# A change to a kernel

A Trainium2 kernel in raw Bass. Each change is traced through the code before it is run; then its result is given, and at the end why.

## The inputs

From the reference program:

~~~python
D_MODEL = 1024
BATCH = 1
SEQ = 512
DEPTH = 2
DEC_BATCH = 8
DEC_SEQ = 8
PAST_LEN = 4096
PAGE_SIZE = 128
HEAD_DIM = 64
RET_WIDTH = D_MODEL // 4
NSA_WIDTH = D_MODEL // 2
GDN_WIDTH = D_MODEL - RET_WIDTH - NSA_WIDTH
MIX_WIDTH = RET_WIDTH + NSA_WIDTH + GDN_WIDTH
RET_HEADS = RET_WIDTH // HEAD_DIM
NSA_HEADS = NSA_WIDTH // HEAD_DIM
NSA_KV_HEADS = 2
NSA_GROUP = NSA_HEADS // NSA_KV_HEADS
GDN_HEADS = GDN_WIDTH // HEAD_DIM
CMP_BLOCK = 32
CMP_STRIDE = 16
SEL_BLOCK = 64
N_SELECT = 16
WINDOW = 512
RET_CHUNK = 64
GDN_CHUNK = 64
CONV_WIDTH = 4
SEL_QBLK = 32
WIN_QBLK = 128
ROPE_THETA = 10000.0
EPS = 1e-6
N_CACHE_SLOTS = 4
PROJ_WIDTH = sum(w for _, w in PROJ_SPLITS)
kernel_name = 'hymba_retention_nsa_gdn_step'
_drawn_inputs = setup_inputs
def setup_inputs(seed: int = 0) -> dict:
    key = jax.random.key(seed)
    ks = jax.random.split(key, 24)
    n_pages = PAST_LEN // PAGE_SIZE
    n_used = DEC_BATCH * n_pages
    n_phys = (5 * n_used + 3) // 4
    win_buf = min(WINDOW, PAST_LEN)
    nrm = lambda k, shape, s: jax.random.normal(k, shape, jnp.float32) * s
    dt = jnp.exp(jax.random.uniform(ks[16], (DEPTH, GDN_HEADS), jnp.float32, math.log(1e-3), math.log(1e-1)))
    return {
        'x_prompt': nrm(ks[0], (BATCH, SEQ, D_MODEL), 1.0),
        'x_sample': nrm(ks[1], (DEC_BATCH, DEC_SEQ, D_MODEL), 1.0),
        'cache_nsa_kv': nrm(ks[2], (DEPTH, n_phys, PAGE_SIZE, N_CACHE_SLOTS, NSA_KV_HEADS, HEAD_DIM), 1.0),
        'page_table': jax.random.permutation(ks[3], n_phys)[:n_used].reshape(DEC_BATCH, n_pages).astype(jnp.int32),
        'state_nsa_win': nrm(ks[4], (DEPTH, DEC_BATCH, win_buf, 2, NSA_KV_HEADS, HEAD_DIM), 1.0),
        'state_ret': nrm(ks[5], (DEPTH, DEC_BATCH, RET_HEADS, HEAD_DIM, HEAD_DIM), 0.5),
        'state_gdn': nrm(ks[6], (DEPTH, DEC_BATCH, GDN_HEADS, HEAD_DIM, HEAD_DIM), 0.1),
        'state_gdn_conv': nrm(ks[7], (DEPTH, DEC_BATCH, CONV_WIDTH - 1, 3 * GDN_WIDTH), 1.0),
        'w_in': nrm(ks[8], (DEPTH, D_MODEL, PROJ_WIDTH), D_MODEL ** -0.5),
        'w_out': nrm(ks[9], (DEPTH, MIX_WIDTH, D_MODEL), MIX_WIDTH ** -0.5),
        'norm_pre': 1.0 + nrm(ks[10], (DEPTH, D_MODEL), 0.02),
        'norm_post': 1.0 + nrm(ks[11], (DEPTH, D_MODEL), 0.02),
        'ret_gn': 1.0 + nrm(ks[12], (DEPTH, RET_WIDTH), 0.02),
        'gdn_norm': 1.0 + nrm(ks[13], (DEPTH, HEAD_DIM), 0.02),
        'gdn_conv': nrm(ks[14], (DEPTH, CONV_WIDTH, 3 * GDN_WIDTH), CONV_WIDTH ** -0.5),
        'gdn_a_log': jnp.log(jax.random.uniform(ks[15], (DEPTH, GDN_HEADS), jnp.float32, 1.0, 16.0)),
        'gdn_dt_bias': dt + jnp.log(-jnp.expm1(-dt)),
        'cmp_w1': nrm(ks[17], (DEPTH, 2, CMP_BLOCK, HEAD_DIM, HEAD_DIM), (CMP_BLOCK * HEAD_DIM) ** -0.5),
        'cmp_b1': nrm(ks[18], (DEPTH, 2, HEAD_DIM), 0.02),
        'cmp_w2': nrm(ks[19], (DEPTH, 2, HEAD_DIM, HEAD_DIM), HEAD_DIM ** -0.5),
    }
def setup_inputs(seed=0):
    import zlib
    import numpy as np
    out = dict(_drawn_inputs(seed))
    spreads = {}
    factors = {'ret_gn': 12.797, 'gdn_norm': 13.052, 'cmp_b1': 37.23, 'cache_nsa_kv': 5.13}
    for name, (base, spread) in spreads.items():
        noise = np.random.default_rng([zlib.crc32(name.encode()), seed]).standard_normal(out[name].shape)
        drawn = base * np.exp(spread * noise) if base else spread * noise
        out[name] = __import__('jax').numpy.asarray(drawn.astype(out[name].dtype))
    for name, factor in factors.items():
        out[name] = (out[name] * factor).astype(out[name].dtype)
    return out
~~~

## The kernel

This version passes the check below. Parts that the changes do not touch are left out, as marked.

~~~python
import concourse.bass as bass
from concourse import mybir
from contextlib import ExitStack, contextmanager
import numpy as np
F32 = mybir.dt.float32
BF16 = mybir.dt.bfloat16
I32 = mybir.dt.int32
ALU = mybir.AluOpType
ACT = mybir.ActivationFunctionType
AX = mybir.AxisListType
D = 1024
SEQ = 512
DEPTH = 2
NB, NT = 8, 8
PAST = 4096
HD = 64
H4 = 4
NH, G, R = 8, 2, 4
WIN = 512
P = 128
KD = D // P
NTILE = 5
ROWS = [P, P, P, P, NB * NT]
# ... lines 24 to 34 left out
PAIRS = 2
GT = PAST // (P * PAIRS)
# ... lines 37 to 40 left out
COLS = NH * NT
NKEYG = 2 * GT + 1
def constants():
# ... lines 44 to 75 left out
    last = [P, NT]
# ... lines 77 to 97 left out
def bf_constants():
# ... lines 99 to 102 left out
    cm = np.zeros((P, 4, 32))
# ... lines 104 to 116 left out
def layout(c):
    at, out = 0, {}
# ... lines 119 to 122 left out
class Steps:
    def __init__(self, sem, names):
        self.sem, self.names, self.at = sem, list(names), {n: i + 1 for i, n in enumerate(names)}
        assert len(self.at) == len(self.names)
        self.next = 0
    def done(self, eng, name, ins):
        assert self.next < len(self.names) and self.names[self.next] == name, (name, self.names[self.next:self.next + 2])
        self.next += 1
        return ins.then_inc(self.sem, 1)
    def link(self, eng, name, ins):
        self.done(eng, name, ins)
        eng.wait_ge(self.sem, self.next)
    def wait(self, eng, name):
        eng.wait_ge(self.sem, self.at[name])
def b_(ap, axis, shape):
    return ap.unsqueeze(axis).broadcast_to(shape)
def build(nc, A, O):
    es = ExitStack()
    used = []
    def sb(scope, name, shape, dt=F32):
        used.append(name)
        name = name if used.count(name) == 1 else f"{name}_{used.count(name)}"
        return scope.enter_context(nc.sbuf_tensor(name, shape, dt))
    @contextmanager
    def stage(sems):
        with ExitStack() as st:
            got = [st.enter_context(nc.semaphore(n)) for n in sems]
            with nc.Block() as block:
                yield block, got
            for s in got:
                nc.gpsimd.sem_clear(s)
            nc.all_engine_barrier()
# ... lines 155 to 158 left out
    with es:
        X = sb(es, "X", [P, NTILE, D])
        MIX = sb(es, "MIX", [P, NTILE, D])
        CF = sb(es, "CF", [P, cn])
        CB = sb(es, "CB", [P, bn], BF16)
        US = sb(es, "US", [P, PROJ])
        QRS = sb(es, "QRS", [P, 2, NH * HD])
        ones = sb(es, "ones", [P, P])
# ... lines 167 to 182 left out
        ident = cf('ident')
        bank = [es.enter_context(nc.psum_tensor(f"bank{i}", [P, 512], F32)) for i in range(8)]
        def bk(i, a=None):
            ap = bank[i][:, :]
            return ap if a is None else ap.rearrange("p (a b) -> p a b", a=a)
# ... lines 188 to 231 left out
def project(nc, A, O, l, scope, sb, stage, v, U, Y, g_log):
    X, ident, bk, MIX = v['X'], v['ident'], v['bk'], v['MIX']
# ... lines 234 to 236 left out
    NC, RING = len(chunks), 4
    hT = sb(scope, "hT", [P, KD, 4 * P + 64])
    W = sb(scope, "W", [P, RING, 2, 512])
    ss = sb(scope, "ss", [P, NTILE])
# ... lines 241 to 252 left out
    XP, XC = A['conv_p'], A['conv_s']
# ... lines 254 to 256 left out
    with stage(["gain", "act_s", "dve_s", "pe_s", "w_used", "proj_done", "e_act", "e_dve", "par", "raw", "shift", "rot", "outs"] +
               [f"w{i}" for i in range(RING)]) as \
            (block, (gain, act_s, dve_s, pe_s, w_used, proj_done, e_act, e_dve, par, raw, shift, rot, outs, *wsem)):
        act = Steps(act_s, [f"{n}{t}" for t in every for n in ("sq", "rt")] + ["al"] + [f"gg{t}" for t in every] + [f"bt{t}" for t in every] +
                    ["ab", "ex", "ln"] + [f"ys{t}" for t in every] + [f"gt{t}" for t in every] + [f"ng{t}" for t in every] + ["sq"] +
                    [f"rg{t}" for t in every])
# ... lines 263 to 267 left out
        wv = A['w_in'][l].rearrange("(k p) c -> p k c", p=P)
# ... lines 269 to 289 left out
        def _(e):
# ... lines 291 to 297 left out
            def shifted(t):
                if t:
                    dve.wait(e, f"c3a{t-1}")
                for k in range(1, 4):
                    src = XP[3 - k + t * P:3 - k + (t + 1) * P, :] if t < 4 else XC[:, 3 - k:3 - k + NT, :]
# ... lines 303 to 325 left out
            for t in every:
                have(e, C_RAW - 1, t)
                have(e, C_RAW, t)
                e.dma_start(XP[3 + t * P:3 + (t + 1) * P, :] if t < 4 else XC[:, 3:3 + NT, :], U[t][:, GQKV:GQKV + CW]).then_inc(raw, 16)
# ... lines 330 to 342 left out
            e.dma_start(O['conv_prompt'][l, 0], XP[SEQ:SEQ + 3, :]).then_inc(outs, 16)
            e.dma_start(O['conv_sample'][l], XC[:, NT:NT + 3, :]).then_inc(outs, 16)
            e.dma_start(O['win_sample'][l].rearrange("b s a g d -> b s (a g d)")[:, 0:WIN - NT, :],
                        A['state_nsa_win'][l].rearrange("b s a g d -> b s (a g d)")[:, NT:WIN, :]).then_inc(outs, 16)
# ... lines 347 to 356 left out
            e.wait_ge(outs, 16 * (3 + 2 * NTILE))
            e.wait_ge(rot, 64)
        @block.scalar
        def _(e):
            for t in every:
                n = ROWS[t]
                x = xn[0:n, t % 2, :]
                if t >= 2:
                    pe.wait(e, f"T{t-2}")
# ... lines 366 to 399 left out
        def _(e):
# ... lines 401 to 403 left out
            e.wait_ge(gain, 16)
            for t in every:
                n = ROWS[t]
                act.wait(e, f"rt{t}")
                dve.link(e, f"rs{t}", nc.vector.reciprocal(ss[0:n, t:t + 1], ss[0:n, t:t + 1]))
                dve.done(e, f"xn{t}", nc.vector.tensor_scalar(xn[0:n, t % 2, :], X[0:n, t, :], ss[0:n, t:t + 1], None, ALU.mult))
                pe.wait(e, f"T{t}")
# ... lines 411 to 415 left out
            def rope(nm, t, src, dst, s, w):
                n, m = ROWS[t], w // 32
                co, si = cos[0:n, t, :], sin[0:n, t, :]
                A1 = ta[0:n, 0:s * w].rearrange("p (s m c) -> p s m c", s=s, m=m)
# ... lines 420 to 464 left out
            act.wait(e, "sq")
# ... lines 466 to 530 left out
def load_states(e, S, src, loaded, l):
    for h in range(H4):
        hp, o = h // 2, (h % 2) * HD
        e.dma_start(S[o:o + HD, :, hp, o:o + HD], src[l].rearrange("b h d e -> h d b e")[h]).then_inc(loaded, 16)
def retention(nc, A, O, l, scope, sb, stage, v, U):
# ... lines 536 to 543 left out
    S = sb(scope, "S", [P, 2, P])
# ... lines 545 to 551 left out
    bk, cf, ident, MIX = v['bk'], v['cf'], v['ident'], v['MIX']
    dn = ["z1", "z2"]
    pn = []
# ... lines 555 to 566 left out
    with stage(["dve_s", "act_s", "pe_s", "loaded", "gl", "outs"]) as (block, (dve_s, act_s, pe_s, loaded, gl, outs)):
# ... lines 568 to 571 left out
        def _(e):
# ... lines 573 to 576 left out
            for h in range(H4):
                hp, o = h // 2, (h % 2) * HD
                e.dma_start(O['ret_sample'][l].rearrange("b h d e -> h d b e")[h], SS[o:o + HD, :, hp, o:o + HD]).then_inc(outs, 16)
            dve.wait(e, "s13")
            for h in range(H4):
                hp, o = h // 2, (h % 2) * HD
                e.dma_start(O['ret_prompt'][l, 0, h], S[o:o + HD, hp, o:o + HD]).then_inc(outs, 16)
            e.wait_ge(outs, 2 * H4 * 16)
# ... lines 585 to 641 left out
        def _(e):
# ... lines 643 to 647 left out
            for what, i, t in ORDER:
                u, n, k = U[t], ROWS[t], int(t == 4)
                QK, ATT, KDc = QK_[:, i % 2], ATT_[:, i % 2], KDc_[:, i % 2]
                if what == "front":
                    pe.wait(e, f"T{t}")
# ... lines 653 to 684 left out
                act.wait(e, f"sq{t}")
# ... lines 686 to 696 left out
def delta(nc, A, O, l, scope, sb, stage, v, U, Y, g_log):
    PAIR = [(0, 1), (2, 3), (4,)]
    LEVELS = [7, 7, 3]
    ready = lambda t: [("ready0", t), ("ready1", t)]
# ... lines 701 to 722 left out
    S = sb(scope, "S", [P, 2, P])
    SS = sb(scope, "SS", [P, NB, 2, P])
    VN = sb(scope, "VN", [P, 256])
# ... lines 726 to 729 left out
    bk, cf, ident, MIX = v['bk'], v['cf'], v['ident'], v['MIX']
    heads = lambda t, i: U[t][:, i * 512:(i + 1) * 512].rearrange("p (h c) -> p h c", c=P)
    TT_, ATT_, NTt_ = ([heads(t, i) for t in range(NTILE)] for i in range(3))
    dn, pn, an = ["z1", "z2", "z3"], [], []
# ... lines 734 to 772 left out
    with stage(["dve_s", "act_s", "pe_s", "loaded", "gl", "outs"]) as (block, (dve_s, act_s, pe_s, loaded, gl, outs)):
# ... lines 774 to 776 left out
        def _(e):
# ... lines 778 to 781 left out
            for kv in range(2):
                for half in range(2):
                    for r in range(PAIRS):
                        e.dma_start(W1[r * HD:(r + 1) * HD, kv, :, half * HD:(half + 1) * HD],
                                    A['cmp_w1'][l, kv].rearrange("(h s r) d e -> h r d s e", h=2, r=PAIRS)[half, r]).then_inc(outs, 16)
                for g in range(G):
                    e.dma_start(W2[:, kv, g, g * HD:(g + 1) * HD], A['cmp_w2'][l, kv]).then_inc(outs, 16)
            e.dma_start(v['B1'][:, :], A['cmp_b1'][l].rearrange("k e -> e k"), allow_slow_non_contiguous=True).then_inc(outs, 16)
            dve.wait(e, "s13")
            for h in range(H4):
                hp, o = h // 2, (h % 2) * HD
                e.dma_start(O['gdn_prompt'][l, 0, h], S[o:o + HD, hp, o:o + HD]).then_inc(outs, 16)
            dve.wait(e, "ss3s")
            for h in range(H4):
                hp, o = h // 2, (h % 2) * HD
                e.dma_start(O['gdn_sample'][l].rearrange("b h d e -> h d b e")[h], SS[o:o + HD, :, hp, o:o + HD]).then_inc(outs, 16)
            e.wait_ge(outs, (13 + 2 * H4) * 16)
        @block.scalar
        def _(e):
            for what, x in ORDER:
# ... lines 802 to 810 left out
                if what == "ready0":
# ... lines 812 to 815 left out
                    src = bk(1, 4)[:, :, P - 1:P] if t < 4 else bk(1, 4)[:, :, NT - 1:64:NT]
# ... lines 817 to 824 left out
        def _(e):
            before = "z2"
            for what, x in ORDER:
# ... lines 828 to 854 left out
                if what == "ready0":
# ... lines 856 to 861 left out
                    for i in range(6):
                        src = y[:, i * P:(i + 1) * P] if i < 4 else kb[0:n, (i - 4) * P:(i - 3) * P]
# ... lines 864 to 912 left out
        def _(e):
# ... lines 914 to 923 left out
            for what, x in ORDER:
                if what == "level":
# ... lines 926 to 933 left out
                    for t in tiles:
                        n, lane = ROWS[t], t % 2
                        T, TT = T_[lane], TT_[t]
# ... lines 937 to 952 left out
                if what == "ready0":
# ... lines 954 to 964 left out
                    pe.wait(e, f"T{t}")
# ... lines 966 to 983 left out
                if what == "state1":
                    pe.wait(e, f"vn{t}")
# ... lines 986 to 1004 left out
                if what == "state3":
                    dve.link(e, f"sq{t}", nc.vector.tensor_tensor(T1[0:n, 0:256], Ot[0:n, :], Ot[0:n, :], ALU.mult))
                    dve.link(e, f"va{t}", nc.vector.tensor_reduce(st[0:n, 2, :], h3(T1[0:n, 0:256]), AX.X, ALU.add))
                    act.wait(e, f"rt{t}")
# ... lines 1009 to 1021 left out
class Compress:
    RING = 4
# ... lines 1024 to 1029 left out
        self.seq, self.before = seq, before
# ... lines 1031 to 1034 left out
    def side_by_side(self, e, dve, pe, i, slot):
        if i >= self.RING or self.before:
            pe.wait(e, self.name("T", i - self.RING))
        dve.done(e, self.name("R", i), nc_(self.v).vector.tensor_copy(
            self.RP[:, i % self.RING, :, :, :].rearrange("p h r d -> p r h d"),
            self.PC[:, slot, :, :].rearrange("p r (h d) -> p r h d", d=HD)))
    def transposes(self, e, pe, act, dve, i):
        dve.wait(e, self.name("R", i))
        if i >= 2 or self.before:
            act.wait(e, self.name("X", i - 2))
        if i == 0 and self.before:
            dve.wait(e, f"C0{self.before}")
        for h in range(2 * G):
            mm = nc_(self.v).tensor.transpose(self.v['bk'](6 + i % 2, 4)[:, h, :],
                                              self.RP[:, i % self.RING, h, :, :].rearrange("p r d -> p (r d)"), self.v['cf']('by_place'))
        pe.done(e, self.name("T", i), mm)
    def copy_out(self, e, act, pe, i):
        pe.wait(e, self.name("T", i))
        act.done(e, self.name("X", i), nc_(self.v).scalar.activation(
            self.columns()[:, :, :, i, :], self.v['bk'](6 + i % 2).rearrange("p (h s n) -> p s h n", h=2 * G, s=SEG // PAIRS), ACT.Copy))
    def halves(self, e, pe, act, kv, rows=(0, SEG // PAIRS), tiles=None):
        lo, hi = tiles or (0, self.nt)
        if rows[0] == 0 and kv == 0:
            act.wait(e, self.name("X", hi - 1))
# ... lines 1059 to 1064 left out
    def half_copy(self, e, act, pe, dve, kv):
        pe.wait(e, f"H{kv}{self.seq}")
        if kv:
            dve.wait(e, f"A0{self.seq}")
        act.done(e, f"HT{kv}{self.seq}", nc_(self.v).scalar.activation(
            self.HT[:, 0:G * self.ns], self.v['bk'](self.HALVES[kv])[HD:P, 0:G * self.ns], ACT.Copy))
    def join(self, e, dve, act, pe, kv):
        ns = self.ns
        act.wait(e, f"HT{kv}{self.seq}")
        if kv:
            pe.wait(e, f"C0{self.seq}")
        both = lambda ap: ap.rearrange("p (g n) -> p g n", g=G)
        dve.done(e, f"A{kv}{self.seq}", nc_(self.v).vector.tensor_tensor(
            self.HS[:, :, 0:ns - 1], both(self.v['bk'](self.HALVES[kv])[0:HD, 0:G * ns])[:, :, 0:ns - 1], both(self.HT[:, 0:G * ns])[:, :, 1:ns], ALU.add))
# ... lines 1079 to 1098 left out
            dve.done(e, f"C0{self.seq}", nc_(self.v).vector.tensor_copy(self.KC[:, 0:self.ns], self.v['bk'](out)[:, 0:self.ns]))
        else:
            dve.done(e, f"C1{self.seq}", nc_(self.v).vector.tensor_copy(self.VC[0:m, 0:self.nc, :], self.v['bk'](out, 4)[0:m, 0:self.nc, :]))
def nc_(v):
    return v['nc']
def prompt_attention(nc, A, O, l, scope, sb, stage, v, U):
    bk, cb, ident, MIX = v['bk'], v['cb'], v['ident'], v['MIX']
# ... lines 1106 to 1117 left out
    with stage(["dve_s", "act_s", "pe_s", "rows"]) as (block, (dve_s, act_s, pe_s, rows)):
# ... lines 1119 to 1128 left out
        def _(e):
# ... lines 1130 to 1135 left out
            dve.wait(e, "C1")
# ... lines 1137 to 1164 left out
        def _(e):
# ... lines 1166 to 1173 left out
            dve.wait(e, "C0")
# ... lines 1175 to 1190 left out
    SUM = sb(scope, "SUM", [P, 2, NH])
# ... lines 1192 to 1196 left out
    with stage(["score", "shift", "exped", "turned", "copied_dve", "copied_act", "used", "link_s", "merged"]) as \
            (block, (score, shift, exped, turned, copied_dve, copied_act, used, link_s, merged)):
        copied = [copied_dve, copied_act]
# ... lines 1200 to 1202 left out
        def copy(e, u):
# ... lines 1204 to 1209 left out
            (nc.scalar.activation(o, i, ACT.Copy) if u % 2 else nc.vector.tensor_copy(o, i)).then_inc(copied[u % 2], 1)
        @block.tensor
        def _(e):
            def scores(u):
                qt, br, h = units[u]
                g, r, n = h // R, h % R, keys(u)
                if u >= DEEP:
                    e.wait_ge(exped, u - DEEP + 1)
# ... lines 1218 to 1221 left out
            def turn(u):
                n = keys(u)
                e.wait_ge(exped, u + 1)
                if u >= 2:
                    e.wait_ge(copied[u % 2], u // 2)
# ... lines 1227 to 1230 left out
            def values(u):
                qt, br, h = units[u]
                g, n, q = h // R, keys(u), u // NH
                e.wait_ge(copied[u % 2], u // 2 + 1)
                if h == 0 and q >= 2:
                    e.wait_ge(merged, q - 1)
                for j in range(-(-n // P)):
                    m = min(P, n - j * P)
                    vv = VC[0:m, 0, g * HD:(g + 1) * HD] if br == 0 else U[j][:, NKV + P + 256 * br + g * HD:NKV + P + 256 * br + (g + 1) * HD]
                    mm = nc.tensor.matmul(bk(4 + q % 2)[:, h * HD:(h + 1) * HD], PT[0:m, u % 2, j, :], vv, start=(j == 0), stop=(j == -(-n // P) - 1))
                mm.then_inc(used, 1)
# ... lines 1242 to 1249 left out
        def _(e):
            for u in range(NU + 2):
                if u >= 2 and u % 2:
                    copy(e, u - 2)
                if u < NU:
# ... lines 1255 to 1259 left out
                    nc.scalar.activation(Pr[:, u % DEEP, 0:n], sbank(u)[:, 0:n], ACT.Exp, scale=SCALE, bias=mx[:, u % DEEP, 1:2],
                                         accum_out=SUM[:, (u // NH) % 2, h:h + 1]).then_inc(exped, 1)
        @block.vector
        def _(e):
            links = [0]
            def link(ins):
                links[0] += 1
                ins.then_inc(link_s, 1)
                e.wait_ge(link_s, links[0])
# ... lines 1269 to 1273 left out
            def merge(u):
# ... lines 1275 to 1278 left out
                e.wait_ge(exped, u + 1)
# ... lines 1280 to 1298 left out
def sample_attention(nc, A, O, l, scope, sb, stage, v):
    bk, cf, cb, ident, MIX, US = v['bk'], v['cf'], v['cb'], v['ident'], v['MIX'], v['US']
# ... lines 1301 to 1311 left out
    PW = sb(scope, "PW", [P, 4, 256])
    PB = sb(scope, "PB", [P, 2 + 5 + NKEYG, COLS])
    QBD = sb(scope, "QBD", [P, 2, NB, COLS])
    KNT = sb(scope, "KNT", [P, 2, NB * NT])
    KN = sb(scope, "KN", [P, 2, P])
    VN = sb(scope, "VNn", [P, 2, P])
    VNA = US[64:64 + NT, 0:NB * 2 * P].rearrange("t (b i d) -> t b i d", b=NB, i=2)
    win_rows = scope.enter_context(nc.semaphore("win_rows"))
    OT = sb(scope, "OT", [P, 3, R, NB, NT])
# ... lines 1321 to 1327 stand in the diff
    top = sb(scope, "top", [16, 3, NBLK + 1])
    t8 = sb(scope, "t8", [16, 2, 8])
    BT = sb(scope, "BT", [HD, COLS], BF16)
    ids = sb(scope, "ids", [1, 2, NB * GT], I32)
# ... lines 1332 to 1343 left out
    with stage(["dve_s", "pe_s", "kv", "idl"]) as (block, (dve_s, pe_s, kv, idl)):
# ... lines 1345 to 1347 left out
        def _(e):
# ... lines 1349 to 1356 left out
            for i in range(2):
                e.dma_start(VNA[:, :, i, :], A['new_kv'].rearrange("b t c -> t b c")[:, :, 256 * (i + 1) + P:256 * (i + 2)]).then_inc(kv, 16)
# ... lines 1359 to 1373 left out
        def _(e):
# ... lines 1375 to 1378 left out
            for i in range(2):
                pe.wait(e, f"q{i}")
                for g in range(G):
                    o = g * HD
                    dve.done(e, f"q{i}{g}", nc.vector.tensor_copy(
                        QBD[o:o + HD, i, :, g * 32:(g + 1) * 32].rearrange("p b (r t) -> p b r t", r=R),
                        bk(i, 8)[o:o + HD, 0:R, 0:64].rearrange("p r (b t) -> p b r t", b=NB)))
            pe.wait(e, "k")
            dve.done(e, "k", nc.vector.tensor_copy(KNT[:, :, :], bk(2, 8)[:, 0:2, 0:64]))
    SEL = 7
    KEYS, TURNS, WINDOW = (0, 1), 3, 4
    W_AT, S_AT, C_AT, S_OUT = 5, 5, 2, 1
    last = NB - 1
    half = GT // 2
    NO = RP[0:64].rearrange("p k h r d -> p (k h r d)")[:, 0:3 * 512].rearrange("p (i c) -> p i c", i=3)
    names_pe, names_act, names_dve = [], [], []
    for p in range(-1, NB):
# ... lines 1396 to 1419 stand in the diff
        def transfers(e, side):
            r = REGS[side]
            def ahead(q, a, z):
                at_q, n = (q, SLOTS) if a < SLOTS else (q + 1, 0)
# ... lines 1424 to 1426 left out
                for i in range(a, z):
                    dve.wait(e, f"R{i}.{q}")
# ... lines 1429 to 1436 left out
            for p in range(-1, NB):
# ... lines 1438 to 1441 left out
                if 0 <= p < last:
                    if side == 0:
                        pe.wait(e, f"wpv.{p}")
# ... lines 1445 to 1458 left out
        def _(e):
            def max_t(a, bank, s, ready, b):
                dve.wait(e, f"{ready}.{b}")
                pe.done(e, f"{a}mt.{b}", nc.tensor.transpose(bk(bank)[0:COLS, 0:P], MX[:, s, :], ident))
            def neg_b(a, bank, s, b):
                dve.wait(e, f"{a}nd.{b}")
                pe.done(e, f"{a}nb.{b}", nc.tensor.matmul(bk(bank)[:, P:P + COLS], v['ones'][0:COLS, :], nd[:, s, :], start=True, stop=True))
# ... lines 1466 to 1471 stand in the diff
                pe.done(e, done, mm)
            def key_t(b, j):
                for side in range(2):
                    e.wait_ge(sel_rows[side][j], 32 * (b + 1))
# ... lines 1476 to 1478 left out
            def key_scores(b, j):
                out = bk(KEYS[j // 2 % 2], 8)
                if j == 0:
                    dve.wait(e, f"cs0.{b}")
                if j == 2 and b:
                    dve.wait(e, f"so1.{b-1}")
# ... lines 1485 to 1489 left out
                if j % 2:
                    if j == 1:
                        dve.wait(e, f"bt.{b}")
# ... lines 1493 to 1501 left out
            def window_scores(b):
                out = bk(WINDOW, 8)
                act.wait(e, f"wt.{b}")
                dve.wait(e, f"kn.{b}")
# ... lines 1506 to 1513 left out
            win_v = [PW[:, c, P:256] for c in range(4)] + [VN[:, 1, :]]
            cmp_v = [VC[:, c, :] for c in range(2)]
            sel_v = [PSg[:, i, P:256] for i in range(2 * GT)] + [VN[:, 0, :]]
            for p in range(-1, NB):
                a, c, b, q = p >= 0, p < last, p, p + 1
                cb_, cq = cps[max(b, 0)], cps[min(q, last)]
                def T(i):
                    for k in (i, i + 1) if c else ():
                        cq.transposes(e, pe, act, dve, k)
                if a:
                    key_t(b, 0)
                    dve.wait(e, f"pr1.{b}")
# ... lines 1526 to 1529 left out
                for j in range(8):
# ... lines 1531 to 1539 left out
                    if a and j == 0:
                        dve.wait(e, f"bi.{b}")
                        pe.done(e, f"scT.{b}", nc.tensor.transpose(bk(C_AT)[0:HD, 400:416], top[:, 1, 0:HD], ident[0:16, 0:16]))
                    if a and j == 1:
                        dve.wait(e, f"C1.{b}")
# ... lines 1545 to 1548 left out
                    if a and j == 3:
                        max_t('w', W_AT, 0, "wx0", b)
                    if a and j == 4:
                        neg_b('w', W_AT, 0, b)
                    if a and j == 6:
                        sum_b('w', W_AT, 0, b)
                    if a and j == 7:
                        dve.wait(e, f"wrc.{b}")
                        values(f"wpv.{b}", W_AT, win_v, 2, 0, 5)
                    if c and 4 <= j < 7:
                        if a and j == 4:
                            dve.wait(e, f"co1.{b}")
# ... lines 1561 to 1569 stand in the diff
                    neg_b('s', S_AT, 0, b)
                if c:
                    cq.halves(e, pe, act, 0, (7, 8), (half, GT))
                    if a:
                        dve.wait(e, f"S4.{b}")
                    cq.halves(e, pe, act, 1, (0, 4))
                    cq.second(e, pe, act, dve, 0)
                    cq.halves(e, pe, act, 1, (4, 6))
                    dve.wait(e, f"C0.{q}")
                    if a:
                        dve.wait(e, f"S2.{b}")
                    for k in range(2):
                        mm = nc.tensor.matmul(bk(0, 8)[:, k, :], KC[:, k * P:(k + 1) * P], QBD[:, 0, q, :], start=True, stop=(k == 0))
# ... lines 1583 to 1589 left out
                    max_t('c', C_AT, 1, "cx0", q)
                if a:
                    act.wait(e, f"se1.{b}")
                    values(f"spq1.{b}", S_OUT, sel_v, SEL, 8, 16)
                if c:
# ... lines 1595 to 1601 stand in the diff
                    cq.halves(e, pe, act, 1, (7, 8))
                    sum_b('c', C_AT, 1, q)
# ... lines 1604 to 1614 stand in the diff
                dve.wait(e, ready)
                ap = PB[:, o:o + n, :]
                act.done(e, name, nc.scalar.activation(ap, ap, ACT.Exp, scale=SCALE))
            def kt(b, j):
                pe.wait(e, f"kt{j}.{b}")
                act.done(e, f"kt{j}.{b}", nc.scalar.activation(PSg[:, 4 * j:4 * j + 4, 0:P], bk(TURNS, 4), ACT.Copy))
            for p in range(-1, NB):
                a, c, b, q = p >= 0, p < last, p, p + 1
                cb_, cq = cps[max(b, 0)], cps[min(q, last)]
                def X(i):
# ... lines 1625 to 1650 left out
        def _(e):
# ... lines 1652 to 1660 left out
            def shifted(name, s, src, o, n):
                dve.done(e, name, nc.vector.tensor_tensor(PB[:, o:o + n, :], src, b_(sm[:, s, 0, :], 1, [P, n, COLS]), ALU.add))
            def keep_scores(b, k):
                pe.wait(e, f"ks{2*k+1}.{b}")
# ... lines 1665 to 1673 stand in the diff
                dve.link(e, f"{a}rc.{b}", nc.vector.reciprocal(sm[:, s, 3, :], sm[:, s, 2, :]))
            def outs(a, bank, s, br, b):
                pe.wait(e, f"{a}pv.{b}")
                for g in range(G):
                    o = g * HD
                    dve.link(e, f"{a}o{g}.{b}", nc.vector.tensor_tensor(OT[o:o + HD, br, :, b, :],
                                                                        bk(bank)[o:o + HD, 256 + g * 32:256 + (g + 1) * 32].rearrange("p (r t) -> p r t", r=R),
                                                                        sm[o:o + HD, s, 3, g * 32:(g + 1) * 32].rearrange("p (r t) -> p r t", r=R), ALU.mult))
            for p in range(-1, NB):
                a, c, b, q = p >= 0, p < last, p, p + 1
                cb_, cq = cps[max(b, 0)], cps[min(q, last)]
                W, C = bk(WINDOW, 8), bk(0, 8)[:, 0:2, :]
                def Rr(lo, hi, q):
                    for i in range(lo, hi) if q < NB else ():
                        for side in range(2):
                            e.wait_ge(pc_rows[side][i % SLOTS], 16 * (2 * q + i // SLOTS + 1))
                        cps[q].side_by_side(e, dve, pe, i, i % SLOTS)
# ... lines 1691 to 1698 stand in the diff
                    dve.link(e, f"r1.{b}", nc.vector.match_replace(top[:, 1, 0:NBLK], t8[:, 0, :], top[:, 0, 0:NBLK], -1.0))
# ... lines 1700 to 1707 stand in the diff
                                                                 bk(C_AT)[0:HD, 400:416].rearrange("p (g t) -> p g t", g=G).unsqueeze(2).broadcast_to([HD, G, R, NT])))
                Rr(6, 8, q)
                if a:
                    keep_scores(b, 0)
# ... lines 1712 to 1721 left out
                if a:
                    minus_max('w', W_AT, 0, b)
                    shifted(f"ws0.{b}", 0, W[:, 2:7, :], 2, 5)
                    dve.done(e, f"S4.{b}", nc.vector.tensor_copy(PB[:, SEL + 2 * GT, :], W[:, 7, :]))
# ... lines 1726 to 1739 stand in the diff
                    cq.join(e, dve, act, pe, 0)
                if a:
                    for k in range(1, 4):
                        n = 8 if k < 3 else 9
# ... lines 1744 to 1746 left out
                Rr(0, 4, q + 1)
                if c:
                    pe.wait(e, f"c4.{q}")
                    biggest(f"cx0.{q}", 1, C)
# ... lines 1751 to 1769 stand in the diff
                    NO[:, i, :].rearrange("p (g r d) -> p g r d", g=G, r=R), bk(bank)[0:64, :].rearrange("p (r g d) -> p g r d", r=R, g=G),
                    US[0:64, NGATE + i * NH:NGATE + (i + 1) * NH].rearrange("p (g r) -> p g r", g=G).unsqueeze(3).broadcast_to([64, G, R, HD]), ALU.mult))
                if i:
                    dve.link(e, f"a{i}", nc.vector.tensor_tensor(NO[:, 0, :], NO[:, 0, :], NO[:, i, :], ALU.add))
            dve.link(e, "mix", nc.vector.tensor_tensor(MIX[0:64, 4, 256:768], NO[:, 0, :], US[0:64, NG:NG + 512], ALU.mult))
    nc.gpsimd.dma_reset()
    for s in pc_rows[0] + pc_rows[1] + sel_rows[0] + sel_rows[1] + [win_rows]:
        nc.gpsimd.sem_clear(s)
    nc.all_engine_barrier()
def out_project(nc, A, l, scope, sb, stage, v):
# ... lines 1780 to 1799 stand in the diff
                n = ROWS[t]
                if t >= 2:
                    dve.wait(e, f"m1{t-2}")
# ... lines 1803 to 1819 stand in the diff
                                          start=(k == 0), stop=(k == KD - 1))
                    if k == KD - 1:
# ... lines 1822 to 1837 stand in the diff
                n = ROWS[t]
                pe.wait(e, f"T{t}")
                for h in range(2):
                    dve.done(e, f"m{h}{t}", nc.vector.tensor_copy(mT[:, 4 * h:4 * h + 4, t * P:t * P + n], bk(2 * (t % 2) + h, 4)[:, :, 0:n]))
# ... lines 1842 to 1848 stand in the diff
                dve.link(e, f"x{t}", nc.vector.tensor_tensor(X[0:n, t, :], X[0:n, t, :], y, ALU.add))
INPUTS = ['x_prompt', 'x_sample', 'cache_nsa_kv', 'page_table', 'state_nsa_win', 'state_ret', 'state_gdn', 'state_gdn_conv',
          'w_in', 'w_out', 'norm_pre', 'norm_post', 'ret_gn', 'gdn_norm', 'gdn_conv', 'gdn_a_log', 'gdn_dt_bias',
          'cmp_w1', 'cmp_b1', 'cmp_w2']
# ... lines 1853 to 1859 left out
def kernel(**inputs):
# ... lines 1861 to 1869 left out
    A = {n: nc.dram_tensor(f"in_{n}", a.shape, mybir.dt.from_np(a.dtype), kind="ExternalInput").ap() for n, a in arrays.items()}
    O = {n: nc.dram_tensor(f"out_{n}", s, F32, kind="ExternalOutput").ap() for n, s in OUTPUTS}
    for n, s in SCRATCH:
        A[n] = nc.dram_tensor(f"scratch_{n}", s, F32, kind="Internal").ap()
# ... lines 1874 to 1876 left out
~~~

## The check

Each version is built for the chip and then run in the instruction-level simulator with its race detector on. The run must end, and the outputs must be finite and agree with the reference within bounds. A version can fail by a data race, a semaphore race, a deadlock, NaN or inf, wrong values, a read of memory that it has not written, or a refusal by the build. The simulator fills memory that was never written with NaN and refuses most reads of bytes that still belong to an earlier tile. The race detector takes semaphore waits and drains, with what follows from them, as order. Queue order serves between TensorE's matmuls and transposes, except in the row-tile case below; on another engine it does not order a compute instruction's write after an earlier compute instruction's read, whatever the distance. It also counts as data races, when nothing orders them, two engines on one PSUM bank and 32-partition quadrant, reads included; two matmuls from different row tiles of one tiling mode into one bank and quadrant; and two Pool instructions in which different Q7 cores both read or both write the same 16 partitions, the cores being counted from each operand's start partition. A wait on an engine's compute instruction covers its earlier compute instructions. Most reads of SBUF or PSUM bytes last written under another tensor's name are refused, padding included.

## Change 1, to the kernel above

~~~diff
--- before.py
+++ after.py
@@ -1321,7 +1321,7 @@
     RP = sb(scope, "RP", [P, 4, 2 * G, PAIRS, HD])
     MX = sb(scope, "MX", [P, 2, COLS])
     MQ = sb(scope, "MQ", [P, 4, COLS])
-    sm = sb(scope, "sm", [P, 2, 4, COLS])
+    sm = sb(scope, "sm", [P, 2, 5, COLS])
     PR = sb(scope, "PR", [P, 2, 2, COLS])
     m1 = sb(scope, "m1", [COLS, 2])
     nd = sb(scope, "nd", [COLS, 2, COLS])
@@ -1396,24 +1396,26 @@
         a, c = p >= 0, p < last
         at = lambda s: [f"{x}.{p}" for x in s.split()] if a else []
         co = lambda s: [f"{x}.{p + 1}" for x in s.split()] if c else []
+        pr = lambda s: [f"{x}.{p - 1}" for x in s.split()] if p > 0 else []
         nx = lambda s: [f"{x}.{p + 2}" for x in s.split()] if p + 1 < last else []
         names_pe += at("kt0 sc") + co("T0 T1")
         for j in range(8):
             names_pe += at((f"kt{j+1} " if j < 7 else "") + f"ks{j}") + at({0: "C1"}.get(j, ""))
             names_pe += co(f"T{2*j+2} T{2*j+3}" if j < 7 else "")
             names_pe += at({0: "scT", 1: "cpv wt", 2: "w4", 3: "wmt", 4: "wnb", 6: "wsb", 7: "wpv"}.get(j, ""))
-        names_pe += at("smt snb") + co("H0 C0 c4") + at("spq0") + co("cmt") + at("spq1") + co("cnb") + at("ssb spq2") + co("H1 csb") + at("spv")
+        names_pe += (["t0"] if not c else []) + at("smt") + (["t2"] if not c else []) + at("snb") + co("H0 C0 c4") + at("spq0") + co("cmt") + at("spq1") + co("cnb") + \
+            at("spq2") + co("H1 csb") + at("spv ssb")
         names_act += at("kt0 HS1") + co("X0 X1")
         for j in range(8):
             names_act += (at(f"kt{j+1}") + co(f"X{2*j+2} X{2*j+3}") if j < 7 else []) + at({1: "wt", 4: "we"}.get(j, ""))
         names_act += co("HT0 HS0") + at("se0 se1 se2 se3") + co("ce HT1")
         names_dve += co("R0 R1 R2 R3") if not a else []
-        names_dve += at("kn vn sf t1 r1 t2 r2 bi") + co("R4 R5") + at("C1 bt") + co("R6 R7") + at("S0 xq0 co0 co1") + co("R8 R9") + at("wx0") + \
-            co("R10 R11") + at("S1 xq1 wm wnd") + co("R12 R13") + at("wnm ws0 S4 S2 xq2") + co("R14 R15") + at("wps wcl wrc S3 xq3")
-        names_dve += at("wo0 wo1 sx0 sx1 sx2 sx3 sm snd snm ss0") + co("A0") + at("ss1 ss2 ss3") + co("C0") + nx("R0 R1 R2 R3") + \
-            co("cx0 cm cnd cnm cs0") + at("sps scl src") + co("cps A1 ccl crc pn pr0 pr1") + at("so0 so1")
-    names_pe += ["t0", "t2", "t1"]
-    names_dve += ["m0", "m2", "a2", "m1", "a1", "mix"]
+        names_dve += at("sf t1 r1 t2 r2 bi kn") + pr("scl src") + co("R4 R5") + pr("so0 so1") + at("vn") + at("C1 bt") + co("R6 R7") + at("S0 xq0 co0 co1") + co("R8 R9") + at("wx0") + \
+            co("R10 R11") + at("S1 xq1 wm wnd") + co("R12 R13") + at("wnm ws0 S4 S2 xq2") + co("R14 R15") + at("wps wcl wrc S3 xq3 sx0 sx1 sx2 sx3 sm snd")
+        names_dve += at("wo0 wo1 snm ss0") + co("A0") + at("ss1 ss2 ss3") + co("C0") + nx("R0 R1 R2 R3") + \
+            co("cx0 cm cnd cnm cs0 cps") + at("sp0") + co("ccl crc pn pr0 pr1 A1") + at("sp1")
+    names_pe += ["t1"]
+    names_dve += [f"scl.{last}", f"src.{last}", f"so0.{last}", f"so1.{last}", "m0", "m2", "a2", "m1", "a1", "mix"]
     with stage(["dve_s", "act_s", "pe_s"]) as (block, (dve_s, act_s, pe_s)):
         pe, act, dve = Steps(pe_s, names_pe), Steps(act_s, names_act), Steps(dve_s, names_dve)
         cps = [Compress(v, GT, PC, RP, XT, HT, HS, KC, VC, f".{q}", f".{q-1}" if q else None) for q in range(NB)]
@@ -1466,6 +1468,16 @@
             def sum_b(a, bank, s, b):
                 dve.wait(e, f"{a}ps.{b}")
                 pe.done(e, f"{a}sb.{b}", nc.tensor.matmul(bk(bank)[:, 192:256], v['ones'][:, :], sm[:, s, 1, :], start=True, stop=True))
+            def sum_two(bank, b):
+                for k in range(2):
+                    dve.wait(e, f"sp{k}.{b}")
+                    mm = nc.tensor.matmul(bk(bank)[:, 192:256], v['ones'][:, :], sm[:, 0, 1 + 3 * k, :], start=(k == 0), stop=(k == 1))
+                pe.done(e, f"ssb.{b}", mm)
+            def turn_out(i, bank, ready):
+                dve.wait(e, f"{ready}.{last}")
+                for r in range(R):
+                    mm = nc.tensor.transpose(bk(bank, 4)[0:64, r, :], OT[:, i, r, :, :].rearrange("p b t -> p (b t)"), ident)
+                pe.done(e, f"t{i}", mm)
             def values(done, bank, vs, o, lo, hi):
                 for i in range(lo, hi):
                     mm = nc.tensor.matmul(bk(bank)[:, 256:320], vs[i], PB[:, o + i, :], start=(i == 0), stop=(i == len(vs) - 1))
@@ -1561,9 +1573,12 @@
                         cq.halves(e, pe, act, 0, ((0, 3), (3, 6), (6, 8))[j - 4], (0, half))
                 if c:
                     cq.halves(e, pe, act, 0, (0, 4), (half, GT))
-                if a:
-                    dve.wait(e, f"wo1.{b}")
+                if not c:
+                    turn_out(0, 6, "co1")
+                if a:
                     max_t('s', S_AT, 0, "sx3", b)
+                if not c:
+                    turn_out(2, 7, "wo1")
                 if c:
                     cq.halves(e, pe, act, 0, (4, 7), (half, GT))
                 if a:
@@ -1595,7 +1610,6 @@
                     neg_b('c', C_AT, 1, q)
                     cq.halves(e, pe, act, 1, (6, 7))
                 if a:
-                    sum_b('s', S_AT, 0, b)
                     act.wait(e, f"se2.{b}")
                     values(f"spq2.{b}", S_OUT, sel_v, SEL, 16, 24)
                 if c:
@@ -1604,11 +1618,8 @@
                 if a:
                     act.wait(e, f"se3.{b}")
                     values(f"spv.{b}", S_OUT, sel_v, SEL, 24, 2 * GT + 1)
-            for i, bank, ready in ((0, 6, "co1"), (2, 7, "wo1"), (1, 3, "so1")):
-                dve.wait(e, f"{ready}.{last}")
-                for r in range(R):
-                    mm = nc.tensor.transpose(bk(bank, 4)[0:64, r, :], OT[:, i, r, :, :].rearrange("p b t -> p (b t)"), ident)
-                pe.done(e, f"t{i}", mm)
+                    sum_two(S_AT, b)
+            turn_out(1, 3, "so1")
         @block.scalar
         def _(e):
             def ex(name, ready, o, n):
@@ -1665,9 +1676,9 @@
                 ap = PB[:, SEL + 8 * k:SEL + 8 * k + 8, :]
                 dve.link(e, f"S{k}.{b}", nc.vector.tensor_copy(ap, bk(KEYS[k % 2], 8)))
                 dve.done(e, f"xq{k}.{b}", nc.vector.tensor_reduce(MQ[:, k, :], ap.rearrange("p n c -> p c n"), AX.X, ALU.max))
-            def sums(a, s, exped, o, n, b):
+            def sums(name, s, at_, exped, o, n, b):
                 act.wait(e, f"{exped}.{b}")
-                dve.link(e, f"{a}ps.{b}", nc.vector.tensor_reduce(sm[:, s, 1, :], PB[:, o:o + n, :].rearrange("p n c -> p c n"), AX.X, ALU.add))
+                dve.link(e, f"{name}.{b}", nc.vector.tensor_reduce(sm[:, s, at_, :], PB[:, o:o + n, :].rearrange("p n c -> p c n"), AX.X, ALU.add))
             def inverse(a, bank, s, b):
                 pe.wait(e, f"{a}sb.{b}")
                 dve.link(e, f"{a}cl.{b}", nc.vector.tensor_scalar(sm[:, s, 2, :], bk(bank)[:, 192:256], 1e-30, None, ALU.max))
@@ -1691,8 +1702,6 @@
                 if not a:
                     Rr(0, 4, q)
                 if a:
-                    dve.done(e, f"kn.{b}", nc.vector.tensor_copy(KN[:, :, 0:NT], KNT[:, :, b * NT:(b + 1) * NT]))
-                    dve.done(e, f"vn.{b}", nc.vector.tensor_copy(VN[0:NT, :, :], VNA[:, b, :, :]))
                     pe.wait(e, f"sc.{b}")
                     dve.link(e, f"sf.{b}", nc.vector.tensor_tensor(top[:, 0, 0:NBLK], bk(C_AT)[0:16, 320:320 + NBLK], cf('force')[0:16, :], ALU.add))
                     dve.link(e, f"t1.{b}", nc.vector.max(t8[:, 0, :], top[:, 0, 0:NBLK]))
@@ -1700,8 +1709,15 @@
                     dve.link(e, f"t2.{b}", nc.vector.max(t8[:, 1, :], top[:, 1, 0:NBLK]))
                     dve.link(e, f"r2.{b}", nc.vector.match_replace(top[:, 2, 0:NBLK], t8[:, 1, :], top[:, 1, 0:NBLK], -1.0))
                     dve.link(e, f"bi.{b}", nc.vector.tensor_scalar(top[:, 1, 0:NBLK], top[:, 2, 0:NBLK], -0.5, NEG, ALU.is_gt, ALU.mult))
+                if a:
+                    dve.done(e, f"kn.{b}", nc.vector.tensor_copy(KN[:, :, 0:NT], KNT[:, :, b * NT:(b + 1) * NT]))
+                if p > 0:
+                    inverse('s', S_AT, 0, b - 1)
                 Rr(4, 6, q)
-                if a:
+                if p > 0:
+                    outs('s', S_OUT, 0, 1, b - 1)
+                if a:
+                    dve.done(e, f"vn.{b}", nc.vector.tensor_copy(VN[0:NT, :, :], VNA[:, b, :, :]))
                     cb_.keep(e, dve, pe, 1)
                     pe.wait(e, f"scT.{b}")
                     dve.link(e, f"bt.{b}", nc.vector.tensor_copy(BT[:, :].rearrange("p (g r t) -> p g r t", g=G, r=R),
@@ -1726,14 +1742,14 @@
                     keep_scores(b, 2)
                 Rr(14, 16, q)
                 if a:
-                    sums('w', 0, "we", 2, 5, b)
+                    sums("wps", 0, 1, "we", 2, 5, b)
                     inverse('w', W_AT, 0, b)
                     keep_scores(b, 3)
-                    outs('w', W_AT, 0, 2, b)
                     dve.link(e, f"sx0.{b}", nc.vector.tensor_tensor(MX[:, 0, :], MQ[:, 0, :], PB[:, SEL + 2 * GT, :], ALU.max))
                     for k in range(1, 4):
                         dve.link(e, f"sx{k}.{b}", nc.vector.tensor_tensor(MX[:, 0, :], MX[:, 0, :], MQ[:, k, :], ALU.max))
                     to_row('s', S_AT, 0, b)
+                    outs('w', W_AT, 0, 2, b)
                     minus_max('s', S_AT, 0, b)
                     shifted(f"ss0.{b}", 0, PB[:, SEL:SEL + 8, :], SEL, 8)
                 if c:
@@ -1751,19 +1767,20 @@
                     to_row('c', C_AT, 1, q)
                     minus_max('c', C_AT, 1, q)
                     shifted(f"cs0.{q}", 1, C, 0, 2)
-                if a:
-                    sums('s', 0, "se3", SEL, NKEYG, b)
-                    inverse('s', S_AT, 0, b)
+                    sums("cps", 1, 1, "ce", 0, 2, q)
+                if a:
+                    sums("sp0", 0, 1, "se1", SEL, GT, b)
                 if c:
-                    sums('c', 1, "ce", 0, 2, q)
-                    cq.join(e, dve, act, pe, 1)
                     inverse('c', C_AT, 1, q)
                     dve.link(e, f"pn.{q}", nc.vector.tensor_tensor(PR[:, 0, :, :], PB[:, 0:2, :], b_(sm[:, 1, 3, :], 1, [P, 2, COLS]), ALU.mult))
                     for k in range(2):
                         dve.done(e, f"pr{k}.{q}", nc.vector.tensor_reduce(PR[:, 1, k, 0:16].rearrange("p (g t) -> p g t", g=G),
                                                                           PR[:, 0, k, :].rearrange("p (g r t) -> p g t r", g=G, r=R), AX.X, ALU.add))
-                if a:
-                    outs('s', S_OUT, 0, 1, b)
+                    cq.join(e, dve, act, pe, 1)
+                if a:
+                    sums("sp1", 0, 4, "se3", SEL + GT, NKEYG - GT, b)
+            inverse('s', S_AT, 0, last)
+            outs('s', S_OUT, 0, 1, last)
             for i, bank in ((0, 6), (2, 7), (1, 3)):
                 pe.wait(e, f"t{i}")
                 dve.link(e, f"m{i}", nc.vector.tensor_tensor(
@@ -1780,20 +1797,20 @@
     X, MIX, ident, bk = v['X'], v['MIX'], v['ident'], v['bk']
     mT = sb(scope, "mT", [P, KD, 4 * P + 64])
     W = sb(scope, "Wo", [P, KD, D])
-    YO = sb(scope, "YO", [P, 2, D])
+    YO = sb(scope, "YO", [P, NTILE, D])
     sq = sb(scope, "sq", [P, D])
     ss = sb(scope, "ss", [P, NTILE])
     gpost = sb(scope, "gpost", [P, D])
-    with stage(["w_half", "gain", "act_s", "dve_s", "pe_s"]) as (block, (w_half, gain, act_s, dve_s, pe_s)):
-        pe = Steps(pe_s, [f"T{t}" for t in range(NTILE)] + [f"{x}{t}" for t in range(NTILE) for x in ("y0", "y1")])
+    with stage(["w_left", "w_right", "gain", "act_s", "dve_s", "pe_s"]) as (block, (w_left, w_right, gain, act_s, dve_s, pe_s)):
+        pe = Steps(pe_s, [f"T{t}" for t in range(NTILE)] + [f"y{h}{t}" for h in range(2) for t in range(4)] + ["y04", "y14"])
         dve = Steps(dve_s, [f"{x}{t}" for t in range(NTILE) for x in ("m0", "m1")] + [f"{x}{t}" for t in range(NTILE) for x in ("rc", "g", "x")])
-        act = Steps(act_s, [f"{x}{t}" for t in range(NTILE) for x in ("c0", "c1", "sq", "rt")])
+        act = Steps(act_s, [f"c0{t}" for t in range(4)] + [f"{x}{t}" for t in range(4) for x in ("c1", "sq", "rt")] + ["c04", "c14", "sq4", "rt4"])
         @block.sync
         def _(e):
             e.dma_start(gpost[:, :], A['norm_post'][l].partition_broadcast(P)).then_inc(gain, 16)
             wv = A['w_out'][l].rearrange("(k p) c -> p k c", p=P)
             for h in range(2):
-                e.dma_start(W[:, :, h * 512:(h + 1) * 512], wv[:, :, h * 512:(h + 1) * 512]).then_inc(w_half, 16)
+                e.dma_start(W[:, :, h * 512:(h + 1) * 512], wv[:, :, h * 512:(h + 1) * 512]).then_inc((w_left, w_right)[h], 16)
         @block.tensor
         def _(e):
             for t in range(NTILE):
@@ -1803,17 +1820,15 @@
                 for k in range(KD):
                     mm = nc.tensor.transpose(bk(2 * (t % 2) + k // 4, 4)[:, k % 4, 0:n], MIX[0:n, t, k * P:(k + 1) * P], ident[0:n, 0:n])
                 pe.done(e, f"T{t}", mm)
-            e.wait_ge(w_half, 32)
-            for t in range(NTILE):
-                n = ROWS[t]
-                dve.wait(e, f"m1{t}")
-                if t >= 2:
-                    act.wait(e, f"c1{t-2}")
-                for h in range(2) if t < 4 else ():
+            for h in range(2):
+                e.wait_ge((w_left, w_right)[h], 16)
+                for t in range(4):
+                    dve.wait(e, f"m1{t if h == 0 else NTILE - 1}")
                     for k in range(KD):
-                        mm = nc.tensor.matmul(bk(4 + 2 * (t % 2) + h)[0:n, :], mT[:, k, t * P:t * P + n], W[:, k, h * 512:(h + 1) * 512],
+                        mm = nc.tensor.matmul(bk(4 - 4 * h + t), mT[:, k, t * P:(t + 1) * P], W[:, k, h * 512:(h + 1) * 512],
                                               start=(k == 0), stop=(k == KD - 1))
                     pe.done(e, f"y{h}{t}", mm)
+            act.wait(e, "c01")
             for k in range(KD):
                 for h in range(2):
                     mm = nc.tensor.matmul(bk(4 + h)[h * 64:(h + 1) * 64, :], mT[:, k, 4 * P:4 * P + 64], W[:, k, h * 512:(h + 1) * 512],
@@ -1822,16 +1837,23 @@
                         pe.done(e, f"y{h}4", mm)
         @block.scalar
         def _(e):
-            for t in range(NTILE):
+            def copied(h, t):
                 n = ROWS[t]
-                if t >= 2:
-                    dve.wait(e, f"x{t-2}")
-                for h in range(2):
-                    pe.wait(e, f"y{h}{t}")
-                    act.link(e, f"c{h}{t}", nc.scalar.activation(YO[0:n, t % 2, h * 512:(h + 1) * 512],
-                                                                     bk(4 + 2 * (t % 2) + h)[0:n, :] if t < 4 else bk(4 + h)[h * 64:(h + 1) * 64, :], ACT.Copy))
-                act.link(e, f"sq{t}", nc.scalar.activation(sq[0:n, :], YO[0:n, t % 2, :], ACT.Square, accum_out=ss[0:n, t:t + 1]))
+                pe.wait(e, f"y{h}{t}")
+                src = bk(4 - 4 * h + t) if t < 4 else bk(4 + h)[h * 64:(h + 1) * 64, :]
+                act.link(e, f"c{h}{t}", nc.scalar.activation(YO[0:n, t, h * 512:(h + 1) * 512], src, ACT.Copy))
+            def rooted(t):
+                n = ROWS[t]
+                act.link(e, f"sq{t}", nc.scalar.activation(sq[0:n, :], YO[0:n, t, :], ACT.Square, accum_out=ss[0:n, t:t + 1]))
                 act.link(e, f"rt{t}", nc.scalar.activation(ss[0:n, t:t + 1], ss[0:n, t:t + 1], ACT.Sqrt, scale=1.0 / D, bias=v['eps'][0:n, :]))
+            for t in range(4):
+                copied(0, t)
+            for t in range(4):
+                copied(1, t)
+                rooted(t)
+            for h in range(2):
+                copied(h, 4)
+            rooted(4)
         @block.vector
         def _(e):
             for t in range(NTILE):
@@ -1842,7 +1864,7 @@
             e.wait_ge(gain, 16)
             for t in range(NTILE):
                 n = ROWS[t]
-                y = YO[0:n, t % 2, :]
+                y = YO[0:n, t, :]
                 act.wait(e, f"rt{t}")
                 dve.link(e, f"rc{t}", nc.vector.reciprocal(ss[0:n, t:t + 1], ss[0:n, t:t + 1]))
                 dve.link(e, f"g{t}", nc.vector.scalar_tensor_tensor(y, y, ss[0:n, t:t + 1], gpost[0:n, :], ALU.mult, ALU.mult))
~~~

### Trace

Step 1. The hunks, in order.
- `sm` grows from 4 to 5 rows per lane, 512 bytes per partition.
- Name lists: `kn`, `vn`, `scl/src/so0/so1`, `A1` and `ssb` move. `sps` splits into `sp0` and `sp1`. `wo0 wo1` now follow `snd`. `t0`, `t2` are placed inside the last trip.
- PE helpers: `sum_two` (bank 5, columns 192:256) and `turn_out` (banks 6, 7, 3).
- PE: `dve.wait(e, f"wo1.{b}")` is removed ahead of `max_t('s', ...)`. `t0` and `t2` straddle `smt`.
- PE: the old `sum_b('s')` is removed, and `sum_two` follows `spv`.
- DVE: `sums` takes a row. `kn` moves after `bi`, and `vn` after `outs('s')` of b-1. `outs('w')` moves after `to_row('s')`. The sums and inverse are re-ordered.
- `out_project`: `YO` gets 5 slots (+12 KiB), there are two weight semaphores, h is the outer loop over banks 4-7 then 0-3, and the scalar order changes.

Step 2. Do the name lists match the issue order? PE at p=0: `smt`, halves, `snb`, H0, C0, c4, spq0, cmt, spq1, cnb, spq2, H1, csb, spv, ssb. That is the code's order. PE at p=7: t0, smt, t2, snb, spq0, spq1, spq2, spv, ssb, then t1 after the loop. This matches. DVE tail: cs0, cps, sp0, ccl, crc, pn, pr0, pr1, A1, sp1, the order of the calls. `Steps.done` does not trip on the printed part.

Step 3. Split sums. `sp0` reads `PB` from SEL for GT=16 columns after `se1`, assuming 8 columns per exp as the `spq` ranges 0:8, 8:16 suggest. `sp1` reads SEL+16 for 33-16=17 columns after `se3`. Row 1 was last read by PE in `wsb`, which `inverse('w')` waited for. Row 4 is written by `sp1` before `sum_two` reads it at index 1+3*1=4. The two matmuls use start (k==0) and stop (k==1), with no other PE write to bank 5 between them. At the next trip, `wps` rewrites row 1 only after `scl` of b-1 has waited on `ssb`. This closes.

Step 4. Delayed inverse and outs. At trip p=1, DVE reads bank 5 in `scl.0` and bank 1 in `so0.0`, `so1.0`. PE's next visible write to bank 5 is `max_t('w', W_AT, 0, "wx0", b)`, and `wx0.1` follows `src.0` on DVE. Bank 1 is next written by `key_scores` with j=2, which has `dve.wait(e, f"so1.{b-1}")`. Does this loop? Before `so1.0`, DVE needs `sc.1`, `ssb.0`, and R4, R5 with T0, T1. PE issues all of them before ks2. There is no cycle. The output bank of `Compress.second` for kv=1 is in left-out lines, so its relation to `scl` stays undecided.

Step 5. `VN` and `KN`. `VN[:, 0, :]` is read by `spv.0`. `vn.1` follows `outs('s', ..., 0)`, which has `pe.wait(e, f"{a}pv.{b}")`, so the overwrite is ordered. `wpv.1` waits on `wrc.1`, later than `vn.1`. `window_scores` waits on `kn.b`. `kn.1` follows DVE's earlier waits on the scores of trip 0.

Step 6. The removed wait. It stood before `max_t('s', S_AT, 0, "sx3", b)`, which writes bank 5, columns 0:128, partitions 0-63. `outs('w', W_AT, ...)` reads bank 5, columns 256:320, on all partitions. Does `smt` meet that read? On DVE, `to_row('s')` now stands before `outs('w')`. Its body is left out, but it produces `sm` and `snd` from the turned maximum, so it must wait for `smt`. `smt` is then complete before `wo0`. This pair is ordered.

Step 7. The next PE write to bank 5 is `snb`: `dve.wait(e, f"{a}nd.{b}")` and then `matmul(bk(bank)[:, P:P + COLS], v['ones'][0:COLS, :], ...)`. It writes columns 128:192 of bank 5 on all 128 partitions, so all four quadrants. The DVE order is now `... sx3 sm snd`, `wo0 wo1 snm ss0`. The wait on `snd.0` is met before `wo0.0` even starts. Does another wait order `snb.0` after `wo1.0`? At p=0, c is true (0 < 7), so `turn_out(2, 7, "wo1")` is skipped. Between `smt.0` and `snb.0` PE issues only `cq.halves(e, pe, act, 0, (4, 7), (half, GT))`. Its printed wait is on ACT and only when rows[0] == 0 and kv == 0; rows[0] is 4 here. The rest of its body is left out, but its call takes no `dve`. Before the change `outs('w')` stood ahead of `sx0` on VectorE, so `snb`'s own wait on `snd` covered its reads; the move behind `to_row('s')` takes that cover away.

Step 8. The reverse order: does `wo0.0` or `wo1.0` wait for `snb.0`? `outs` waits only on `wpv.0`, and `link` waits on DVE's own semaphore. The wait for `snb` belongs to `minus_max('s')`, which comes after. So `snb.0` on TensorE and `wo0.0`, `wo1.0` on VectorE are released by the same `snd.0`, with nothing between them.

Step 9. Do disjoint columns help? The Trainium skill's PSUM page says a TensorE write and a VectorE read in one bank and 32-partition quadrant collide even at different addresses, with corrupted reads, and the guard must be per bank and quadrant. `wo0` reads partitions 0-63 and `wo1` 64-127, both inside `snb`'s write. The pair recurs for b=0 to 6. At b=7, `turn_out(2, 7, "wo1")` waits before `snb.7`, so only the last trip is guarded.

Step 10. `turn_out`. `t0` in bank 6 waits on `co1.7`. In the last trip there are no transposes to banks 6 and 7. `t2` waits on `wo1.7`, which DVE issues after `snd.7`. That needs `smt.7`, already issued ahead of `t2`. No deadlock arises.

Step 11. `out_project`. For h=0, banks 4-7 have no earlier reader in this stage. For h=1, banks 0-3 wait on `m14`, after every DVE copy from them. The tail writes banks 4 and 5 after `c01`, covering `c00`. Each half of `W` has its own semaphore reaching 16. ACT order c00..c03, then c1t, sqt, rtt, then c04, c14, sq4, rt4 agrees with the list. `YO[.., t, ..]` has one slot per tile. Space cannot be totalled from the printed lines.

Step 12. Weighing. The moves of `scl`, `so`, `vn`, the split sum and the output projection hold on the printed lines. The fault to be met first is at trip p=0 in `sample_attention`: `snb.0` writes bank 5 while `wo0.0`/`wo1.0` may read it, unordered on every schedule. The forecast is a reported data race in the form of a PSUM bank conflict.

Verdict before the run: it fails with a data race (chance of passing: 4 in 100).

### Result

The version failed with a data race.

~~~text
PsumBankConflict: PSUM bank conflict (core 0): DVE READ(bank5) and the earlier PE WRITE(bank5) both use PSUM bank 5, partitions 0-31, and nothing orders them: the earlier instruction is PE instruction #2021 and engine DVE is only synchronized with PE instructions through #2017.
Prior Instruction I-12580 :  PE Matmult wait:S[dve_s]>=81 out=[dt.float32@bank5_set+128:[[512, 128], [1, 64]]] in=[dt.float32@nd_set:[[128, 64], [1, 64]], dt.float32@ones_set:[[128, 64], [1, 128]]] start_tensor_calc=True stop_tensor_calc=True tile_size=(64, 128) tile_position=(0, 0)  update:S[pe_s]++1
Current Instruction I-15663 : DVE TensorTensor wait:S[pe_s]>=65 out=[dt.float32@OT_set+512:[[768, 64], [64, 4], [1, 8]]] in=[dt.float32@bank5_set+256:[[512, 64], [1, 32]], dt.float32@sm_set+192:[[640, 64], [1, 32]]] op=AluOpType.mult  update:S[dve_s]++1
~~~

## Trying a fix

Step 7 found it. The PE Matmult released by dve_s 81, `snd.0`, is `snb.0`, writing bank 5 from column 128; the DVE TensorTensor released by pe_s 65, `wpv.0`, is `wo0.0`. `snb` needs a wait on `wo1`; there, `smt` stays free.

~~~diff
--- before.py
+++ after.py
@@ -1583,4 +1583,5 @@
                     cq.halves(e, pe, act, 0, (4, 7), (half, GT))
                 if a:
+                    dve.wait(e, f"wo1.{b}")
                     neg_b('s', S_AT, 0, b)
                 if c:
~~~

`wo1.b` follows `wo0.b` on VectorE, so both bank 5 reads end before `snb.b`. Neither waits for `snb.b`, and `smt.b` is already issued, so no cycle arises. At b=7 the wait repeats that of `t2`. No semaphore count or space changes. The remaining risk is a fault hidden behind the first one, chiefly the left-out output bank of `second` against the delayed `scl`. Chance of passing: 83 in 100.

The patched version passed the check.

The run confirms that `wo1` ahead of `snb` clears the report and shows no second fault, also none in the left-out output bank of `second`; the patched version was not run on a chip. The patch cures the fault. It gives up the overlap of `snb` with the window reads. Placing `outs('w')` after `minus_max('s')` would order the pair too, but only with `t2` moved behind `snb`: as it stands `t2` waits on `wo1.7` ahead of `snb.7`, and the last trip would deadlock. No run tested the other hunks alone.

## Why change 1 failed

The rule is PSUM exclusivity per bank and 32-partition quadrant. It comes from the message and from the Trainium skill's PSUM page. Before the change, `outs('w')` ran ahead of `sx0`, so `snb`'s own wait on `snd` covered its reads, as did the PE wait on `wo1` ahead of `smt`, through TensorE's program order.

A chip could be harmed too, if the two accesses overlap in time: the skill page gives a hardware error and mostly wrong data for colliding reads, disjoint columns included (not run here).

The trace in hindsight. Steps 7 to 9 decided it, and they hold, as does step 6, which kept `smt` out of the fault. Recounts agree: `PB` splits into 16 and 17, `YO` grows by 12 KiB, and trips b=0 to 6 were exposed. Step 6 inferred the wait inside `to_row` from a left-out body, and step 7 left the rest of `halves` open; the message bears out that nothing there orders the pair. Step 3 assumed 8 columns per exp, and step 4 left the output bank of `second` open. The patched version keeps those lines, and its simulator pass speaks only for the simulator.

To carry over. When a wait is removed and a PSUM read is moved later on its engine, check every following TensorE write to that bank up to the reader's new place, not only the write the wait stood before. Different columns of one bank and quadrant do not separate them.
